# A change to a kernel

A Trainium2 kernel in raw Bass. Each change is traced through the code before it is run; then its result is given, and at the end why.

## The inputs

From the reference program:

~~~python
D_MODEL = 1024
BATCH = 1
SEQ = 256
DEPTH = 2
D_MIX = D_MODEL
SSD_INNER = D_MODEL // 2
SSD_HEAD_DIM = 64
SSD_HEADS = SSD_INNER // SSD_HEAD_DIM
SSD_GROUPS = 2
SSD_HEADS_PER_GROUP = SSD_HEADS // SSD_GROUPS
SSD_STATE = 64
SSD_CONV = 4
SSD_CHUNK = 128
SSD_CONV_DIM = SSD_INNER + 2 * SSD_GROUPS * SSD_STATE
DT_MIN = 0.001
DT_MAX = 0.1
MLA_HEADS = 4
MLA_Q_RANK = D_MODEL // 4
MLA_KV_RANK = D_MODEL // 8
MLA_NOPE = 64
MLA_ROPE = 32
MLA_V = 64
MLA_OUT = MLA_HEADS * MLA_V
MLA_SCALE = (MLA_NOPE + MLA_ROPE) ** -0.5
MLA_Q_BLOCK = 128
ROPE_THETA = 10000.0
GM_GROUPS = 4
GM_GROUP_DIM = 64
GM_WIDTH = GM_GROUPS * GM_GROUP_DIM
GM_CHUNK = 128
IN_SIZES = (SSD_INNER, SSD_INNER, SSD_GROUPS * SSD_STATE, SSD_GROUPS * SSD_STATE, SSD_HEADS,
            MLA_Q_RANK, MLA_KV_RANK, MLA_ROPE, GM_WIDTH, GM_WIDTH)
D_IN = sum(IN_SIZES)
D_FF = 2816
N_EXPERTS = 8
TOP_K = 2
DN_ALPHA = (2 * DEPTH) ** 0.25
DN_BETA = (8 * DEPTH) ** -0.25
LN_EPS = 1e-5
RMS_EPS = 1e-6
def setup_inputs(seed=0):
    out = dict(first_inputs(seed))
    for name, value in second_inputs(seed + 1).items():
        if name != "x":
            out[name + "_2"] = value
    return out
def setup_inputs(seed=0):
    import zlib
    import numpy as np
    out = dict(_drawn_inputs(seed))
    spreads = {}
    factors = {'ssd_conv_b': 3.813,
     'ssd_d': 4.956,
     'ssd_norm_w': 4.964,
     'mla_q_norm': 8.0,
     'mla_kv_norm': 8.0,
     'gm_ln_g': 8.0,
     'gm_ln_b': 8.0,
     'b_mod_2': 3.017,
     'norm_mix_2': 8.0,
     'moba_q_norm_2': 8.0,
     'moba_k_norm_2': 8.0,
     'moba_out_norm_2': 8.0,
     'diff_q_norm_2': 8.0,
     'diff_k_norm_2': 8.0,
     'diff_lambda_2': 4.617,
     'diff_subln_2': 8.0,
     'norm_ffn_2': 7.094}
    for name, (base, spread) in spreads.items():
        noise = np.random.default_rng([zlib.crc32(name.encode()), seed]).standard_normal(out[name].shape)
        drawn = base * np.exp(spread * noise) if base else spread * noise
        out[name] = __import__('jax').numpy.asarray(drawn.astype(out[name].dtype))
    for name, factor in factors.items():
        out[name] = (out[name] * factor).astype(out[name].dtype)
    return out
~~~

## The kernel

This version passes the check below. Parts that the changes do not touch are left out, as marked.

~~~python
from contextlib import ExitStack, nullcontext
import concourse.bass as bass
from concourse import mybir
# ... lines 4 to 10 stand in the diff
ALPHA = (2 * 2) ** 0.25
LAM_INIT = [0.2, 0.35550906759096926]
# ... lines 13 to 18 left out
C_ID, C_TRI, C_MASK, C_SM, C_IOTA, C_ROPE, C_INV, C_ONE = 0, 128, 256, 640, 768, 896, 960, 968
C_ALL = 1096
# ... lines 21 to 28 left out
    def last(self):
        return self.sem, self.n
class Counting:
    def wait_ge(self, sem, value):
        return self
    def then_inc(self, sem, by):
        return self
# ... lines 36 to 54 left out
        before, self.held[b] = self.held[b], key
        self.of_key[key] = self.tiles[b]
        return self.tiles[b], before
    def of(self, *key):
        return self.of_key.get(key, self.tiles[0])
def hybrid_kernel(nc, a, out):
    ctx = ExitStack()
    with ctx:
        def sb(name, shape, dt=F32):
            return ctx.enter_context(nc.sbuf_tensor(name, shape, dt))
# ... lines 65 to 67 left out
        def spaced(at=AT):
# ... lines 69 to 82 left out
        hA, hl = sb_over("hA", [128, 8, 256], "hl")
        hh = sb("hh", [128, 8, 256], F32R)
        spaced()
        XN, xl = sb_over("XN", [128, 2, 1024], "xl")
        YT, yl = sb_over("YT", [128, 8, 256], "yl")
        PT, PTr = sb_over("PT", [128, 4304], "PTr")
        YK = sb("YK", [128, 2, 1024])
        spaced()
        at_qk = (nc.sbuf_base + 31) // 32 * 32
        QK = sb("QK", [128, 4, 4, 256])
# ... lines 93 to 96 left out
        cols = sb("cols", [128, 8, 16])
        cst = sb("cst", [128, C_ALL])
# ... lines 99 to 105 left out
        small = sb("small", [128, 2, 24])
# ... lines 107 to 123 left out
        st = sb("st", [128, 256])
        pos = sb("pos", [128, 2], I32)
# ... lines 126 to 131 stand in the diff
        flag = sb("flag", [128, 1], I32)
        sstat = sb("sstat", [128, 96])
        lam = sb("lam", [128, 2])
        le = sb("le", [128, 4])
        bank = [ctx.enter_context(nc.psum_tensor(f"bank{i}", [128, 512], F32)) for i in range(8)]
        Y = [bank[0:2], bank[2:4]]
        R = Banks(bank[4:8])
        R2 = Banks(bank[1:4])
        ident = cst[:, C_ID:C_ID + 128]
# ... lines 141 to 144 left out
        iota = cst[:, C_IOTA:C_IOTA + 128]
        rope1 = cst[:, C_ROPE:C_ROPE + 64].rearrange("p (t c) -> p t c", t=2)
        inv2 = cst[:, C_INV:C_INV + 8]
        ones = cst[:, C_ONE:C_ONE + 128]
        zc = PT[:, 0:1024].rearrange("p (t c) -> p t c", t=2)
        P1 = PT[:, 1024:2896].rearrange("p (t c) -> p t c", t=2)
        QKf = QK[:, :, :, :].rearrange("p a b c -> p (a b c)")
# ... lines 152 to 188 left out
        yh, ylo = PTr[:, 1536:2560], PTr[:, 2560:3584]
# ... lines 190 to 200 stand in the diff
            return [e for e in (2 * p - 1, 2 * p) if 0 <= e < 8]
        lg, eq, ix, o1, o2 = (sstat[:, 16 * i:16 * i + 16].rearrange("p (t c) -> p t c", t=2) for i in range(5))
        picked, posm = (st2[:, 16 * i:16 * i + 16].rearrange("p (t c) -> p t c", t=2) for i in range(2))
        rv1, rv2, ri1 = (sstat[:, 80 + 2 * i:82 + 2 * i] for i in range(3))
        columns, column = {}, [0]
        def stat(n, *name):
            if name not in columns:
                if column[0] + n > 256:
                    column[0] = 0
                columns[name] = st[:, column[0]:column[0] + n]
                column[0] += n
            return columns[name]
        def bc(v, shape):
            return v.to_broadcast(shape)
# ... lines 215 to 233 left out
        def krows(w):
            return w.rearrange("(k p) c -> p k c", p=128)
# ... lines 236 to 268 left out
        def weave(main, extra, lead=2, tail=1):
# ... lines 270 to 303 left out
                             mods((5, 2), (6, 0), (6, 1), (6, 2), (7, 0), (7, 1), (7, 2)) if l == 0 else []))
# ... lines 305 to 311 stand in the diff
               ("wout2", 0, 1), ("ffn2", 0, "w2", 10), ("wout2", 1, 1), ("ffn2", 1, "w2", 10)]
        sums = {}
# ... lines 314 to 344 left out
        main, many, few = Signals("main"), Signals("many"), Signals("few")
        s_acc, s_pool, s_drain = signal("acc"), signal("pool"), [signal("drain_" + e) for e in ("pe", "act", "dve")]
        s_ring = [signal(f"ring{i}", 16) for i in range(NS)]
        s_c2, s_cst, s_x, s_pa, s_pb, s_pd, s_sm, s_ang = (signal(n, 16) for n in ("c2", "cst", "x", "pa", "pb", "pd", "sm", "ang"))
# ... lines 349 to 354 left out
        def at(*name):
            if counting[0]:
                return main.act.sem, 0
            return when[name]
# ... lines 359 to 386 left out
        def tensor_program(pe):
            R.start()
            def psum(*key):
                ps, before = R.take(key)
                if before is not None:
                    pe.wait_ge(*at("free", *before))
                return ps
# ... lines 394 to 406 left out
            def busy(n, *free, ps=None):
                ps = ps or Y[0][0]
# ... lines 409 to 415 stand in the diff
                R.of_key["sum", m, j] = ps
# ... lines 417 to 447 left out
            def together(m):
                ps = psum("together", m)
                for j in range(2):
                    pe.wait_ge(*at("acc", m, j))
                    for i in range(8):
                        x = pe.matmul(ps[:, 8 * j + i:8 * j + i + 128], sums_at(m, j)[0][:, 128 * i:128 * i + 128], ones, start=True, stop=True)
                x.then_inc(*main.small(("sum", m, 0), ("sum", m, 1)))
            def summed(place):
                for m, j in sums.get(place, []):
# ... lines 457 to 459 left out
                    if j < 2:
# ... lines 461 to 464 left out
                        x.then_inc(*main.small(("sum", m, j)))
                    else:
                        pe.wait_ge(*at("acc", m, j))
                        for h in range(2):
# ... lines 469 to 475 stand in the diff
                        pe.wait_ge(*at(*name))
                    for kk in steps:
                        if t and kk == 2 and second_half:
                            pe.wait_ge(*at(*second_half))
                        if t == 0:
                            ban[kk] = psum(*key, kk)
                        for i in range(2):
# ... lines 483 to 489 stand in the diff
                    pe.wait_ge(*at("y", name, l, i))
# ... lines 491 to 637 left out
            def mixer1(l, m):
# ... lines 639 to 797 left out
                gate_block(1)
# ... lines 799 to 810 stand in the diff
                differences(1)
# ... lines 812 to 835 left out
            def mixer2(l, m):
# ... lines 837 to 920 left out
                to_features((*M, "yT"), YK, [[(*M, "moba", 0)]] * 2, (0,))
# ... lines 922 to 939 stand in the diff
                pe.matmul(ps[:, 0:8], tri, picked[:, 0, :], start=True, stop=True)
                for c, first in ((8, tri), (16, ones)):
# ... lines 942 to 957 stand in the diff
                s = few
                def gather(p, q):
# ... lines 960 to 979 left out
                def turn(G):
                    ps = psum("u", G)
                    pe.wait_ge(*at("few", "u", G))
                    for c in range(2 * len(results_of(G % 6))):
                        x = pe.transpose(ps[:, 128 * c:128 * c + 128], U[:, 128 * c:128 * c + 128], ident)
                    x.then_inc(*s.turn(("few", "u turned", G)))
                def up(G, n):
                    e, g = divmod(G, 6)
                    ps, steps, c = psum("up", G, n), 8 // len(halves_of(g)), 256 * len(results_of(g))
                    for k in halves_of(g):
# ... lines 990 to 997 stand in the diff
                            if kc == 3 and n == "w1" and G:
                                turn(G - 1)
# ... lines 1000 to 1072 left out
            together(2)
            to_features(("h", 2), XN, [[("xn", 2, 0)], [("xn", 2, 1, 0)]], second_half=("xn", 2, 1, 1))
# ... lines 1075 to 1086 stand in the diff
            with pe.If(n > 128):
# ... lines 1088 to 1139 left out
        def scalar_program(act):
# ... lines 1141 to 1158 left out
            def summed(place):
                for m, j in sums.get(place, []):
                    if j == 2:
                        for h in range(2):
                            act.wait_ge(*at("gatesum", m, h))
                            if h == 0 and m >= NG:
                                act.wait_ge(*at("r", m - NG, 1, 1))
                            ps = R2.of("gatesum", 0, h) if m == 0 else R.of("gatesum", m, h)
                            act.activation(gate[m % NG][:, 512 * h:512 * h + 512], ps[:, :], ACT.Identity, bias=(ones[:, 0:1] if m < 4 else 0.0)).then_inc(
                                *main.act(("gate", m, h), ("free", "gatesum", m, h)))
            def roots_next():
                if "roots" in roots:
                    act.wait_ge(*roots["roots"])
                act.activation(warm[:, :], ones[:, 0:1], ACT.Sqrt).then_inc(*main.act())
                roots["roots"] = main.act.last()
            def together(m):
                if m in TOGETHER:
                    act.wait_ge(*at("sum", m, 1))
                    act.activation(both[:, :], R.of("together", m)[:, 0:16], ACT.Copy).then_inc(*main.act(("sums", m), ("free", "together", m)))
            def layer_norm(i):
                roots_next()
                for t in range(2):
                    mv = stat(4, "ln", i)[:, 2 * t:2 * t + 2]
# ... lines 1182 to 1187 left out
            def rms_rows(m, ready):
                roots_next()
                ss = stat(4, "rms", m)
                for t in range(2):
                    for h in range(2):
                        c, v = slice(512 * h, 512 * h + 512), ss[:, 2 * t + h:2 * t + h + 1]
                        act.wait_ge(*at(*ready(t, h)))
                        act.activation(XN[:, t, c], X[:, t, c], ACT.Square, accum_out=v).then_inc(*main.act())
                        act.wait_ge(*main.act.last())
                        if h == 0:
                            act.activation(v, v, ACT.Identity, bias=eps[:, 1:2], scale=1.0 / 1024).then_inc(*main.act())
                        else:
                            act.wait_ge(*main.act.last())
                            act.activation(v, v, ACT.Sqrt, bias=ss[:, 2 * t:2 * t + 1], scale=1.0 / 1024).then_inc(*main.act(("rms", m, t, "sd")))
                    if t == 0:
# ... lines 1203 to 1209 stand in the diff
                        act.wait_ge(*at("cols", m, 1))
                    ps = R.of("h", m, odd)
# ... lines 1212 to 1221 stand in the diff
                        act.wait_ge(*at(*M, "yT", "turned", kk))
                        ps = R.of(*M, "yT", kk)
# ... lines 1224 to 1228 left out
                    else:
                        act.wait_ge(*at(*M, "yT", 2 * kk + 1))
                    act.activation(hh[:, 2 * kk:2 * kk + 2, :], YT[:, 2 * kk:2 * kk + 2, :], ACT.Copy).then_inc(*main.act((*M, "yh", kk)))
# ... lines 1232 to 1287 left out
            def mixer1(l, m):
# ... lines 1289 to 1400 left out
                def scale(kc):
# ... lines 1402 to 1410 left out
                latents()
# ... lines 1412 to 1417 stand in the diff
                    feature_gates(c0)
# ... lines 1419 to 1451 left out
            def mixer2(l, m):
# ... lines 1453 to 1550 left out
                mixed(M, range(1), scale)
                sd((*M, "moba", 1), stat(8, *M, "moba ss", 1))
# ... lines 1553 to 1570 stand in the diff
                def rows_of(p, q, es):
                    ps = R.of("gather", p, q)
                    act.wait_ge(*at("few", "gathered", p, q))
# ... lines 1574 to 1597 left out
                def turn(G):
                    c = 256 * len(results_of(G % 6))
                    act.wait_ge(*at("few", "u turned", G))
                    if G >= 2:
                        act.wait_ge(*at("few", "down", G - 2))
                    act.activation(uhf[:, 512 * (G % 2):512 * (G % 2) + c], R.of("u", G)[:, 0:c], ACT.Copy).then_inc(*s.act(("few", "uh", G)))
# ... lines 1604 to 1647 left out
            def rows(tile, landed, r0, src):
                act.dma_start(tile[r0:r0 + src.shape[0], 0:src.shape[1]], src).then_inc(*landed)
# ... lines 1650 to 1672 left out
            act.wait_ge(*at("lambda sums"))
# ... lines 1674 to 1680 left out
            layer_norm(2)
# ... lines 1682 to 1694 stand in the diff
            with act.If(n > 128):
# ... lines 1696 to 1717 left out
        def vector_program(dve):
# ... lines 1719 to 1721 left out
            def settled():
                dve.wait_ge(*vec.last())
# ... lines 1724 to 1741 left out
                    dve.tensor_copy(cols[:, 0, 0:8], ps).then_inc(*vec(("cols", 0, 0)))
# ... lines 1743 to 1746 left out
                dve.scalar_tensor_tensor(cols[:, 0, 8:16], ps, 1.0, pD[:, 0:8], ALU.add, ALU.mult).then_inc(*vec(("cols", 0, 1)))
# ... lines 1748 to 1759 left out
            def together(m):
                for j in range(2):
                    while ("mod", m, j, 3) in mods_left:
                        gemv(mods_left.pop(0))
                dve.wait_ge(*at("sums", m))
                for j in range(2):
                    columns_of(m, j, both[:, 8 * j:8 * j + 8])
# ... lines 1767 to 1796 left out
                dve.tensor_scalar(ss, ss, 1.0 / n, eps, ALU.mult, ALU.add).then_inc(*vec((*name, "var")))
                dve.wait_ge(*at(*name, "sd"))
                dve.reciprocal(ss, ss).then_inc(*vec())
            def statistics(i, t, h, src, ready):
                dve.wait_ge(*at(*ready))
                dve.bn_stats(stat(12, "ln bs", i, t)[:, 6 * h:6 * h + 6], src[:, t, 512 * h:512 * h + 512]).then_inc(*vec())
            def spread(i, t):
                mv = stat(4, "ln", i).rearrange("p (t c) -> p t c", t=2)
                settled()
                dve.bn_aggr(mv[:, t, :], stat(12, "ln bs", i, t)).then_inc(*vec(("ln", i, t, "var")))
            def root_of(i, t):
                mv = stat(4, "ln", i).rearrange("p (t c) -> p t c", t=2)
# ... lines 1809 to 1812 left out
            def offset(i):
                mv = root_of(i, 0)
                dve.scalar_tensor_tensor(stat(1, "ln offset", i), mv[:, 0, 0:1], -1.0, mv[:, 0, 1:2], ALU.mult, ALU.mult).then_inc(*vec(("ln", i, 0, "offset")))
            def normalized(i, t, src):
                mv = root_of(i, t)
# ... lines 1818 to 1821 left out
            def layer_rows(i, rows, tiles=range(2), s=main):
                dve.wait_ge(*at("ln rows", i))
                for t in tiles:
                    dve.wait_ge(*at("xn", i, t))
                    dve.tensor_tensor(X[:, t, :], XN[:, t, :], rows[:, 0, :], ALU.mult).then_inc(*s.vec())
                    dve.wait_ge(*s.vec.last())
                    dve.tensor_tensor(X[:, t, :], X[:, t, :], rows[:, 1, :], ALU.add).then_inc(*s.vec(("x", i, t)))
            def root(m, t):
                v = stat(4, "rms", m)[:, 2 * t + 1:2 * t + 2]
                dve.wait_ge(*at("rms", m, t, "sd"))
                dve.reciprocal(v, v).then_inc(*vec(("rms", m, t, "root")))
                return v
            def scaled(m):
                v = root(m, 1)
                settled()
# ... lines 1837 to 1843 stand in the diff
                    ps = R.of("h", m, kk)
# ... lines 1845 to 1855 stand in the diff
                        dve.wait_ge(*at(*M, "yT", "turned", kk))
                        ps = R.of(*M, "yT", kk)
                        for i in range(2):
                            x = evac(YT[:, 2 * kk + i, :], ps[:, 256 * i:256 * i + 256])
                            x.then_inc(*vec((*M, "yT", 2 * kk + i), ("free", *M, "yT", kk)))
                    z = slice(2 * kk, 2 * kk + 2)
                    dve.wait_ge(*at(*M, "yh", kk))
                    dve.tensor_tensor(yl[:, z, :], YT[:, z, :], hh[:, z, :].bitcast(F32), ALU.subtract).then_inc(*vec(("y", name, l, kk)))
            def residual(m, t, h, y_of, ready, s=main):
# ... lines 1865 to 1875 left out
            def boundary(m, y_of, ready):
                for t in range(2):
                    for h in range(2):
                        residual(m, t, h, y_of, ready)
                        statistics(m + 1, t, h, XN, ("r", m, t, h))
                        if t == 1 and h == 0:
                            offset(m + 1)
                    spread(m + 1, t)
                normalized(m + 1, 1, XN)
# ... lines 1885 to 1988 left out
            def mixer1(l, m):
# ... lines 1990 to 2160 left out
                def late_features():
# ... lines 2162 to 2164 left out
                    x.then_inc(*vec(("y", "wout", l, 2), ("free", *M, "yT", 2)))
# ... lines 2166 to 2170 left out
                layer_rows(m, rows1, (1,))
# ... lines 2172 to 2181 stand in the diff
                block("win", 1792)
# ... lines 2183 to 2238 left out
                    def b8(v):
                        return bc(v.unsqueeze(2), [128, 2, 8, 8])
# ... lines 2241 to 2320 left out
            def router():
                def b8(v):
                    return bc(v.unsqueeze(2), [128, 2, 8])
                io = bc(iota8.unsqueeze(1), [128, 2, 8])
                def top(vm, oh):
                    settled()
                    dve.tensor_reduce(vm, lg, AXX, ALU.max).then_inc(*vec())
                    settled()
                    dve.tensor_tensor(eq, lg, b8(vm), ALU.not_equal).then_inc(*vec())
                    settled()
                    dve.scalar_tensor_tensor(ix, eq, 64.0, io, ALU.mult, ALU.add).then_inc(*vec())
                    settled()
# ... lines 2333 to 2362 stand in the diff
                dve.reciprocal(rv1, rv1).then_inc(*vec())
                settled()
                dve.tensor_tensor(rv2, rv2, rv1, ALU.mult).then_inc(*vec())
                settled()
                dve.tensor_tensor(o1, o1, b8(rv1), ALU.mult)
                dve.tensor_tensor(o2, o2, b8(rv2), ALU.mult).then_inc(*vec())
                settled()
# ... lines 2370 to 2386 stand in the diff
                        residual(3, t, h, lambda t, h: YK[:, t, 512 * h:512 * h + 512], lambda t, h: [("many", 7, "kept", t, h)], many)
            def moe_picked():
# ... lines 2389 to 2395 stand in the diff
                        for t in range(2):
                            x = dve.tensor_scalar(ga_S[:, p % 2, t, pair_of(e)[1], :], iota, posm[:, t, e:e + 1], None, ALU.is_equal)
                    x.then_inc(*s.vec(("few", "S", p)))
                def rows_of(p, q, es):
                    dve.wait_ge(*at("few", "gathered", p, q))
# ... lines 2401 to 2411 left out
                    dve.tensor_tensor(hgl[e % 3][:, z, :], hg[e % 3][:, z, :], hgh[e % 3][:, z, :].bitcast(F32), ALU.subtract).then_inc(*s.vec(("few", "hg", e, "low", half)))
# ... lines 2413 to 2416 left out
                        dve.tensor_tensor(ylo[:, z], Y[e % 2][h][:, :], yh[:, z].bitcast(F32), ALU.subtract).then_inc(*s.vec(("few", "y", e, h)))
                def turn(G):
                    c = 256 * len(results_of(G % 6))
                    z = slice(512 * (G % 2), 512 * (G % 2) + c)
                    dve.wait_ge(*at("few", "uh", G))
                    dve.tensor_tensor(ulf[:, z], R.of("u", G)[:, 0:c], uhf[:, z].bitcast(F32), ALU.subtract).then_inc(
                        *s.vec(("few", "uT", G), ("free", "u", G)))
                def group(G):
# ... lines 2425 to 2432 left out
                        low_rows(e + 1, 0)
# ... lines 2434 to 2446 stand in the diff
                    dve.wait_ge(*at("few", "silu", G))
# ... lines 2448 to 2523 left out
            boundary(1, sums_in, lambda t, h: [("main", "ffn", 0, "result", t, h)])
            together(2)
# ... lines 2526 to 2539 stand in the diff
                moe_all()
# ... lines 2541 to 2580 left out
        def gpsimd_program(pool):
# ... lines 2582 to 2652 left out
            def lambdas():
                pool.wait_ge(*at("lambda exp"))
                for l in range(2):
                    pool.tensor_tensor(lam[:, l:l + 1], le[:, 2 * l + 1:2 * l + 2], le[:, 2 * l:2 * l + 1], ALU.subtract).then_inc(*s_pool())
                    pool.wait_ge(*s_pool.last())
                    pool.tensor_scalar(lam[:, l:l + 1], lam[:, l:l + 1], -LAM_INIT[l], None, ALU.add).then_inc(*s_pool(("lambda", l)))
            def after_mixer1(l):
# ... lines 2660 to 2662 left out
                pool.wait_ge(*at("Y", "wout", l, 1, 1))
                ln_rows(2 * l + 2, YTr if l else rows1, a["post_ln_g"][l, 1], a["post_ln_b"][l, 1])
# ... lines 2665 to 2670 stand in the diff
            for l in range(2):
# ... lines 2672 to 2675 left out
            for l in range(2):
                row(small[:, l, 0:8], a["ssd_dt_bias"][l], s_sm())
                row(small[:, l, 8:16], a["ssd_a_log"][l], s_sm())
# ... lines 2679 to 2685 stand in the diff
            edges(0)
# ... lines 2687 to 2697 left out
            bias(2, 0, 1, 2)
# ... lines 2699 to 2704 stand in the diff
            bias(6, 0, 1, 2)
            bias(7, 0, 1, 2)
        def sync_program(sp):
            def load(s, n):
                key, parts = plan[n]
# ... lines 2710 to 2722 left out
            def rows(tile, landed, r0, src):
                sp.dma_start(tile[r0:r0 + src.shape[0], 0:src.shape[1]], src).then_inc(*landed)
# ... lines 2725 to 2819 left out
~~~

## The check

Each version is built for the chip and then run in the instruction-level simulator with its race detector on. The run must end, and the outputs must be finite and agree with the reference within bounds. A version can fail by a data race, a semaphore race, a deadlock, NaN or inf, wrong values, a read of memory that it has not written, or a refusal by the build. The simulator fills memory that was never written with NaN and refuses most reads of bytes that still belong to an earlier tile.

## Change 1, to the kernel above

~~~diff
--- before.py
+++ after.py
@@ -4,7 +4,6 @@
 F32 = mybir.dt.float32
 I32 = mybir.dt.int32
 F32R = mybir.dt.float32r
-KEEP, WIDE = mybir.dt.bfloat16, 256
 ALU = mybir.AluOpType
 ACT = mybir.ActivationFunctionType
 AXX = mybir.AxisListType.X
@@ -126,6 +125,9 @@
         rp2 = sb("rp2", [128, 2, 2, 8])
         mlaw = sb("mlaw", [128, 1280])
         rtr = sb("rtr", [128, 8, 8])
+        rtm = sb("rtm", [128, 2, 8, 8])
+        rsum = sb("rsum", [128, 16])
+        rall = sb("rall", [128, 16])
         eps = sb("eps", [128, 2])
         comb = sb("comb", [128, 2, 8])
         st2 = sb("st2", [128, 48])
@@ -190,11 +192,11 @@
         U = PT[:, 3584:4096]
         hAf, hlf = (v[:, :, :].rearrange("p k c -> p (k c)") for v in (hA, hl))
         hT = QKf[:, 2048:4096].rearrange("p (k c) -> p k c", k=8)
+        rT = QKf[:, 2048:4096].rearrange("p (t k c) -> p t k c", t=2, k=8)
         hg = [QKf[:, 1024 * j:1024 * j + 1024].rearrange("p (k s) -> p k s", k=8) for j in range(2)] + [hAf[:, 1024:2048].rearrange("p (k s) -> p k s", k=8)]
         hgl = [hgl2[:, j] for j in range(2)] + [hlf[:, 1024:2048].rearrange("p (k s) -> p k s", k=8)]
         hgh = [hgh2[:, j] for j in range(2)] + [hlf[:, 0:1024].rearrange("p (k s) -> p k s", k=8)]
         xh = hh[:, :, :].rearrange("p (t k) c -> p t (k c)", t=2)
-        lgT = PT[0:8, 3584:3840]
         def pair_of(e):
             return (e + 1) // 2, (e + 1) % 2
         def experts_of(p):
@@ -305,7 +307,7 @@
         split = [key for key, _ in plan if key[0] != "mod" and key not in WHOLE]
         turn_of = {key: i for i, key in enumerate(split)}
         moe0, moe1 = turn_of["moe", 0, "w1", 0, 0], turn_of["moe", 7, "w2", 10]
-        EARLY = 2
+        EARLY = 3
         STAGE = [("win", 0, 1536), ("ffn", 0, "w1", 0, 1), ("win", 1, 1536), ("moe", 0, "w1", 0, 0),
                  ("win2", 0, 7), ("ffn2", 0, "w1", 0, 1), ("win2", 1, 7), ("ffn2", 1, "w1", 0, 1)]
         END = [("wout", 0, 1), ("ffn", 0, "w2", 10), ("wout", 1, 1), ("moe", 0, "w1", 0, 0),
@@ -409,7 +411,7 @@
                 for z in free:
                     pe.wait_ge(*at(*z))
                 for _ in range(n):
-                    pe.matmul(ps[:, :], ones.bitcast(KEEP)[:, 0:128], cst[:, 0:WIDE].bitcast(KEEP), start=True, stop=True)
+                    pe.matmul(ps[:, 0:128], ones, ident, start=True, stop=True)
             def gemv(key):
                 _, m, j, p = key
                 w, ps = ring[where[key] % NS][:, :].rearrange("p (k c) -> p k c", k=2), Y[0][j]
@@ -469,7 +471,7 @@
                             ps = psum("gatesum", m, h)
                             x = pe.matmul(ps[:, :], ones, v[:, 512 * h:512 * h + 512], start=True, stop=True)
                             x.then_inc(*main.small(("gatesum", m, h), ("sum", m, j)))
-            def to_features(key, src, ready, steps=range(4), second_half=None):
+            def to_features(key, src, ready, steps=range(4), second_half=None, s=main):
                 ban = {}
                 for t in range(2):
                     for name in ready[t]:
@@ -483,7 +485,7 @@
                             kc = 2 * kk + i
                             x = pe.transpose(ban[kk][:, 256 * i + 128 * t:256 * i + 128 * t + 128], src[:, t, 128 * kc:128 * kc + 128], ident)
                         if t:
-                            x.then_inc(*main.turn((*key, "turned", kk)))
+                            x.then_inc(*s.turn((*key, "turned", kk)))
             def out_block(name, l, i, y_free, first, tiles):
                 if 0 in tiles:
                     summed(turn_of[name, l, i])
@@ -799,12 +801,16 @@
                 feature_block(768)
                 gate_block(2)
                 latents_turned()
+                if l:
+                    together(3)
                 feature_block(1024)
                 gate_block(3)
                 latents_projected()
                 decays()
                 differences(0)
                 token_block(1792, 256)
+                if l:
+                    router_sums()
                 heads_turned()
                 mla = attention((*M, "mla"), mla_heads(l))
                 next(mla)
@@ -922,18 +928,35 @@
                 out_block("wout2", l, 3, [], False, (1,))
                 to_features((*M, "yT"), YK, [[(*M, "moba", 1)]] * 2, (1,))
                 last_blocks("wout2", l, 0, 1)
+            def router_sums():
+                ps = psum("router sums")
+                pe.wait_ge(*at("router parts"))
+                x = pe.matmul(ps[:, 0:16], ones, rsum[:, :], start=True, stop=True)
+                x.then_inc(*main.small(("router sums",)))
+            def rows_turned(t, half):
+                ps = psum("router rows", t, half)
+                for h in range(half + 1):
+                    pe.wait_ge(*at("r", 2, t, h))
+                for k in range(4):
+                    x = pe.transpose(ps[:, 128 * k:128 * k + 128], XN[:, t, 512 * half + 128 * k:512 * half + 128 * k + 128], ident)
+                x.then_inc(*main.turn(("router rows turned", t, half)))
+            def logits(ps, t, half):
+                pe.wait_ge(*at("router rows", t, half))
+                for k in range(4):
+                    kc = 4 * half + k
+                    x = pe.matmul(ps[:, 8 * t:8 * t + 8], rT[:, t, kc, :], rtm[:, 0, kc, :], start=kc == 0, stop=kc == 7)
+                if t and half:
+                    x.then_inc(*main.small(("router",)))
             def router():
+                rows_turned(0, 0)
+                rows_turned(0, 1)
+                rows_turned(1, 0)
+                rows_turned(1, 1)
                 ps = psum("router")
-                pe.wait_ge(*at("router rows"))
-                for kc in range(8):
-                    pe.wait_ge(*at("hT", 3, kc))
-                    x = pe.matmul(ps[0:8, 0:256], rtr[:, kc, :], hT[:, kc, :], start=kc == 0, stop=kc == 7)
-                x.then_inc(*main.small(("router",)))
-                ps = psum("router turned")
-                pe.wait_ge(*at("router rows made"))
-                for t in range(2):
-                    x = pe.transpose(ps[:, 8 * t:8 * t + 8], lgT[:, 128 * t:128 * t + 128], ident[0:8, 0:8])
-                x.then_inc(*main.turn(("router turned",)))
+                logits(ps, 0, 0)
+                logits(ps, 0, 1)
+                logits(ps, 1, 0)
+                logits(ps, 1, 1)
                 summed((3, "router"))
                 ps = psum("places")
                 pe.wait_ge(*at("picked"))
@@ -942,16 +965,19 @@
                     pe.matmul(ps[:, c:c + 8], first, picked[:, 1, :], start=True, stop=False)
                     x = pe.matmul(ps[:, c:c + 8], ones, picked[:, 0, :], start=False, stop=True)
                 x.then_inc(*main.small(("places",)))
-            def gather_first(half):
-                ps = psum("gather", 0, half)
-                if half == 0:
+            def gather_first(q):
+                ps = psum("gather", 0, q)
+                if q == 0:
+                    for t in range(2):
+                        pe.wait_ge(*at("xn", 3, t))
                     pe.wait_ge(*at("few", "S", 0))
-                for k in range(4):
-                    kc = 4 * half + k
+                for k in range(2):
+                    kc = 2 * q + k
                     for t in range(2):
                         x = pe.matmul(ps[:, 128 * k:128 * k + 128], XN[:, t, 128 * kc:128 * kc + 128], ga_F[:, 0, t, 1, :], start=t == 0, stop=t == 1)
-                x.then_inc(*main.small(("few", "gathered", 0, half)))
+                x.then_inc(*main.small(("few", "gathered", 0, q)))
             def moe_all():
+                to_features(("h", 3), XN, [[], []], s=many)
                 y_free = {("moe", e): [("r", 2, t, h) if e == 0 else ("many", e - 1, "kept", t, h) for t in range(2) for h in range(2)] for e in range(8)}
                 swiglu(many, [("moe", e) for e in range(8)], 3, y_free)
             def moe_picked():
@@ -990,8 +1016,8 @@
                         wh, wl = weights(s, "moe", e, n, g, k)
                         for q in range(steps):
                             kc, z = steps * k + q, slice(c * q, c * q + c)
-                            if n == "w1" and g == 0 and q == 0:
-                                pe.wait_ge(*at("few", "hg", e, "low", k))
+                            if n == "w1" and g == 0 and (q == 0 or e == 0 and q == 2):
+                                pe.wait_ge(*at("few", "hg", e, "low", 2 * k + q // 2 if e == 0 else k))
                             x = product(ps[:, 0:c], hgh[e % 3][:, kc, :], hgl[e % 3][:, kc, :], wh[:, z], wl[:, z], kc == 0, kc == 7)
                             if kc == 3 and steps == 4:
                                 x.then_inc(*s.prod(("use", "few", ("moe", e, n, g, k))))
@@ -1075,12 +1101,9 @@
             busy(2, ("r", 1, 0, 0))
             mixer1(1, 2)
             summed((2, "end"))
-            together(3)
-            to_features(("h", 3), XN, [[("xn", 3, 0)], [("xn", 3, 1, 0)]], second_half=("xn", 3, 1, 1))
-            busy(2, ("r", 2, 0, 0))
             router()
-            gather_first(0)
-            gather_first(1)
+            for q in range(4):
+                gather_first(q)
             pe.wait_ge(*at("flag"))
             n = pe.value_load(flag[0:1, 0:1], min_val=0, max_val=256)
             state = R.i, list(R.held)
@@ -1203,7 +1226,7 @@
                         act.wait_ge(*at("rms", m, 0, "root"))
                         act.activation(XN[:, 0, :], X[:, 0, :], ACT.Copy, scale=ss[:, 1:2]).then_inc(*main.act(("n", m, 0)))
                 together(m)
-            def modulated(m):
+            def modulated(m, s=main):
                 for odd in (1, 3):
                     act.wait_ge(*at("h", m, "turned", odd))
                     if odd == 1:
@@ -1212,10 +1235,10 @@
                     for i in range(2):
                         kc = 2 * odd + i
                         x = act.activation(hT[:, kc, :], ps[:, 256 * i:256 * i + 256], ACT.Identity, bias=cols[:, m, kc:kc + 1], scale=cols[:, m, 8 + kc:9 + kc])
-                        x.then_inc(*main.act(("hT", m, kc), ("free", "h", m, odd)))
+                        x.then_inc(*s.act(("hT", m, kc), ("free", "h", m, odd)))
                 for kk in order_of(m):
                     act.wait_ge(*at("hT", m, 2 * kk + 1))
-                    act.activation(hh[:, 2 * kk:2 * kk + 2, :], hT[:, 2 * kk:2 * kk + 2, :], ACT.Copy).then_inc(*main.act(("hh", m, kk)))
+                    act.activation(hh[:, 2 * kk:2 * kk + 2, :], hT[:, 2 * kk:2 * kk + 2, :], ACT.Copy).then_inc(*s.act(("hh", m, kk)))
             def mixed(M, steps, scale):
                 for kk in steps:
                     if kk < 2:
@@ -1412,6 +1435,8 @@
                 feature_block(512)
                 feature_block(768)
                 latents_turned()
+                if l:
+                    together(3)
                 feature_block(1024)
                 latents_projected()
                 for c0 in (512, 768, 1024):
@@ -1553,18 +1578,41 @@
                 mixed(M, range(1, 2), scale)
                 out_block(0)
                 out_block(1)
+            def router():
+                def rows(t, half):
+                    act.wait_ge(*at("router rows turned", t, half))
+                    act.activation(rT[:, t, 4 * half:4 * half + 4, :], R.of("router rows", t, half)[:, :].rearrange("p (k c) -> p k c", k=4), ACT.Copy).then_inc(
+                        *main.act(("router rows", t, half), ("free", "router rows", t, half)))
+                def root(t):
+                    v = stat(4, "ln", 3)[:, 2 * t + 1:2 * t + 2]
+                    act.wait_ge(*at("ln", 3, t, "var"))
+                    act.activation(v, v, ACT.Sqrt, bias=eps[:, 0:1]).then_inc(*main.act(("ln", 3, t, "sd")))
+                roots_next()
+                root(0)
+                rows(0, 0)
+                rows(0, 1)
+                rows(1, 0)
+                root(1)
+                for t in range(2):
+                    act.wait_ge(*at("router rows turned", t, 1))
+                    act.wait_ge(*at("ln", 3, t, "offset"))
+                    act.activation(XN[:, t, :], XN[:, t, :], ACT.Identity, bias=stat(2, "ln offset", 3)[:, t:t + 1], scale=stat(4, "ln", 3)[:, 2 * t + 1:2 * t + 2]).then_inc(
+                        *main.act(("xn", 3, t)))
             def first_rows():
-                act.wait_ge(*at("few", "gathered", 0, 0))
-                for k in range(4):
-                    x = act.activation(hg[0][:, k, :], R.of("gather", 0, 0)[:, 128 * k:128 * k + 128], ACT.Identity, bias=cols[:, 3, k:k + 1], scale=cols[:, 3, 8 + k:9 + k])
-                x.then_inc(*main.act(("free", "gather", 0, 0)))
-                act.wait_ge(*main.act.last())
-                for half in range(2):
-                    if half:
-                        act.wait_ge(*at("few", "hg", 0, 3))
-                    z = slice(4 * half, 4 * half + 4)
-                    act.activation(hgh[0][:, z, :], hg[0][:, z, :], ACT.Copy).then_inc(*main.act(("few", "hgh", 0, half)))
+                for q in (0, 2):
+                    act.wait_ge(*at("few", "gathered", 0, q))
+                    for k in range(2):
+                        kc = 2 * q + k
+                        x = act.activation(hg[0][:, kc, :], R.of("gather", 0, q)[:, 128 * k:128 * k + 128], ACT.Identity, bias=cols[:, 3, kc:kc + 1], scale=cols[:, 3, 8 + kc:9 + kc])
+                    x.then_inc(*main.act(("free", "gather", 0, q)))
+                    for p in (q, q + 1):
+                        if p == q:
+                            act.wait_ge(*main.act.last())
+                        else:
+                            act.wait_ge(*at("few", "hg", 0, p))
+                        act.activation(hgh[0][:, 2 * p:2 * p + 2, :], hg[0][:, 2 * p:2 * p + 2, :], ACT.Copy).then_inc(*main.act(("few", "hgh", 0, p)))
             def moe_all():
+                modulated(3, many)
                 swiglu(many, *[("moe", e) for e in range(8)])
             def moe_picked():
                 s = few
@@ -1682,13 +1730,13 @@
             modulated(2)
             mixer1(1, 2)
             summed((2, "end"))
-            layer_norm(3)
-            modulated(3)
+            router()
+            high_halves(main, moe0 + 1)
+            summed((3, "router"))
             high_halves(main, moe0 + EARLY - 1)
-            summed((3, "router"))
+            first_rows()
             act.wait_ge(*at("router margins"))
             act.activation(rv2, rv2, ACT.Exp).then_inc(*main.act(("router exp",)))
-            first_rows()
             act.wait_ge(*at("flag"))
             n = act.value_load(flag[0:1, 0:1], min_val=0, max_val=256)
             begun = done[0]
@@ -1837,7 +1885,7 @@
                 for h in range(2):
                     c = slice(512 * h, 512 * h + 512)
                     dve.tensor_scalar(XN[:, 1, c], X[:, 1, c], v, None, ALU.mult).then_inc(*vec(("n", m, 1, h)))
-            def modulated(m):
+            def modulated(m, s=main):
                 for kk in (0, 2):
                     dve.wait_ge(*at("h", m, "turned", kk))
                     dve.wait_ge(*at("cols", m, 1))
@@ -1845,11 +1893,11 @@
                     for i in range(2):
                         kc = 2 * kk + i
                         x = dve.tensor_scalar(hT[:, kc, :], ps[:, 256 * i:256 * i + 256], cols[:, m, 8 + kc:9 + kc], cols[:, m, kc:kc + 1], ALU.mult, ALU.add)
-                        x.then_inc(*vec(("hT", m, kc), ("free", "h", m, kk)))
+                        x.then_inc(*s.vec(("hT", m, kc), ("free", "h", m, kk)))
                 for kk in order_of(m):
                     z = slice(2 * kk, 2 * kk + 2)
                     dve.wait_ge(*at("hh", m, kk))
-                    dve.tensor_tensor(hl[:, z, :], hT[:, z, :], hh[:, z, :].bitcast(F32), ALU.subtract).then_inc(*vec(("h", m, kk)))
+                    dve.tensor_tensor(hl[:, z, :], hT[:, z, :], hh[:, z, :].bitcast(F32), ALU.subtract).then_inc(*s.vec(("h", m, kk)))
             def mixed(M, steps, name, l, evac):
                 for kk in steps:
                     if kk >= 2:
@@ -2172,10 +2220,15 @@
                 feature_block(512)
                 time_steps_after()
                 feature_block(768)
+                if l:
+                    together(3)
+                    router_parts()
                 feature_block(1024)
                 decays()
                 roped()
                 differences(0)
+                if l:
+                    router_sums()
                 mla = attention((*M, "mla"), mla_heads(l), MLA_SCALE)
                 next(mla)
                 differences(1)
@@ -2333,30 +2386,33 @@
                     dve.tensor_reduce(ri1, ix, AXX, ALU.min).then_inc(*vec())
                     settled()
                     dve.tensor_tensor(oh, io, b8(ri1), ALU.is_equal).then_inc(*vec())
+                settled()
+                dve.wait_ge(*at("places' numbers"))
                 dve.wait_ge(*at("router"))
-                dve.tensor_copy(lgT, R.of("router")[0:8, 0:256]).then_inc(*vec(("router rows made",), ("free", "router")))
-                dve.wait_ge(*at("router turned"))
-                dve.tensor_copy(lg, R.of("router turned")[:, 0:16].rearrange("p (t c) -> p t c", t=2)).then_inc(*vec(("free", "router turned")))
+                for t in range(2):
+                    x = dve.scalar_tensor_tensor(lg[:, t, :], R.of("router")[:, 8 * t:8 * t + 8], stat(4, "ln", 3)[:, 2 * t + 1:2 * t + 2], eq[:, t, :], ALU.mult, ALU.add)
+                x.then_inc(*vec(("free", "router")))
                 top(rv1, o1)
                 settled()
                 dve.scalar_tensor_tensor(lg, o1, -3.0e38, lg, ALU.mult, ALU.add).then_inc(*vec())
                 top(rv2, o2)
                 settled()
                 dve.tensor_tensor(picked, o1, o2, ALU.add).then_inc(*vec(("picked",)))
-                layer_rows(3, YK, (1,))
                 settled()
                 ps = R.of("places")
                 dve.wait_ge(*at("places"))
-                dve.tensor_reduce(st2[:, 32:33], ps[:, 16:24], AXX, ALU.max)
-                dve.tensor_tensor(posm, ps[:, 0:16].rearrange("p (t c) -> p t c", t=2), picked, ALU.mult).then_inc(*vec(("free", "places")))
-                settled()
-                dve.tensor_copy(flag[:, :], st2[:, 32:33]).then_inc(*vec(("flag",)))
-                dve.tensor_scalar(posm, posm, 1.0, None, ALU.subtract).then_inc(*vec())
-                dve.tensor_tensor(rv2, rv2, rv1, ALU.subtract).then_inc(*vec(("router margins",)))
+                dve.tensor_tensor(posm, ps[:, 0:16].rearrange("p (t c) -> p t c", t=2), picked, ALU.mult).then_inc(*vec())
                 settled()
                 for t in range(2):
                     x = dve.tensor_scalar(ga_S[:, 0, t, 1, :], iota, posm[:, t, 0:1], None, ALU.is_equal)
                 x.then_inc(*vec(("few", "S", 0)))
+                dve.tensor_reduce(st2[:, 32:33], ps[:, 16:24], AXX, ALU.max).then_inc(*vec(("free", "places")))
+                settled()
+                dve.tensor_copy(flag[:, :], st2[:, 32:33]).then_inc(*vec(("flag",)))
+                dve.tensor_tensor(rv2, rv2, rv1, ALU.subtract).then_inc(*vec(("router margins",)))
+            def gates_of_picked():
+                def b8(v):
+                    return bc(v.unsqueeze(2), [128, 2, 8])
                 dve.wait_ge(*at("router exp"))
                 dve.tensor_scalar(rv1, rv2, 1.0, None, ALU.add).then_inc(*vec())
                 settled()
@@ -2370,17 +2426,52 @@
                 dve.tensor_tensor(comb[:, :, :], o1, o2, ALU.add).then_inc(*vec())
                 settled()
             def first_rows():
-                dve.wait_ge(*at("few", "gathered", 0, 1))
-                for k in range(4):
-                    x = dve.tensor_scalar(hg[0][:, 4 + k, :], R.of("gather", 0, 1)[:, 128 * k:128 * k + 128], cols[:, 3, 12 + k:13 + k], cols[:, 3, 4 + k:5 + k], ALU.mult, ALU.add)
-                x.then_inc(*vec(("free", "gather", 0, 1), ("few", "hg", 0, 3)))
+                for q in (1, 3):
+                    dve.wait_ge(*at("few", "gathered", 0, q))
+                    for k in range(2):
+                        kc = 2 * q + k
+                        x = dve.tensor_scalar(hg[0][:, kc, :], R.of("gather", 0, q)[:, 128 * k:128 * k + 128], cols[:, 3, 8 + kc:9 + kc], cols[:, 3, kc:kc + 1], ALU.mult, ALU.add)
+                    x.then_inc(*vec(("few", "hg", 0, q), ("free", "gather", 0, q)))
+                    settled()
+                    for p in (q - 1, q):
+                        z = slice(2 * p, 2 * p + 2)
+                        dve.wait_ge(*at("few", "hgh", 0, p))
+                        dve.tensor_tensor(hgl[0][:, z, :], hg[0][:, z, :], hgh[0][:, z, :].bitcast(F32), ALU.subtract).then_inc(*vec(("few", "hg", 0, "low", p)))
+            def router_parts():
+                dve.wait_ge(*at("router rows landed"))
+                dve.wait_ge(*at("cols", 3, 1))
+                for i, c in ((0, 8), (1, 0)):
+                    x = dve.tensor_tensor(rtm[:, i], rtr[:, :, :], bc(cols[:, 3, c:c + 8].unsqueeze(2), [128, 8, 8]), ALU.mult)
+                x.then_inc(*vec())
                 settled()
-                for half in range(2):
-                    z = slice(4 * half, 4 * half + 4)
-                    dve.wait_ge(*at("few", "hgh", 0, half))
-                    dve.tensor_tensor(hgl[0][:, z, :], hg[0][:, z, :], hgh[0][:, z, :].bitcast(F32), ALU.subtract).then_inc(*vec(("few", "hg", 0, "low", half)))
+                dve.tensor_reduce(rsum[:, :].rearrange("p (i e) -> p i e", i=2), rtm[:, :, :, :].rearrange("p i k e -> p i e k"), AXX, ALU.add).then_inc(*vec(("router parts",)))
+            def router_sums():
+                dve.wait_ge(*at("router sums"))
+                dve.tensor_copy(rall[:, :], R.of("router sums")[:, 0:16]).then_inc(*vec(("free", "router sums")))
+            def to_router():
+                def shifted(t):
+                    mv = stat(4, "ln", 3)
+                    dve.wait_ge(*at("ln", 3, t, "sd"))
+                    dve.reciprocal(mv[:, 2 * t + 1:2 * t + 2], mv[:, 2 * t + 1:2 * t + 2]).then_inc(*vec())
+                    settled()
+                    off = stat(2, "ln offset", 3)[:, t:t + 1]
+                    dve.scalar_tensor_tensor(off, mv[:, 2 * t:2 * t + 1], -1.0, mv[:, 2 * t + 1:2 * t + 2], ALU.mult, ALU.mult).then_inc(*vec(("ln", 3, t, "offset")))
+                    settled()
+                    dve.scalar_tensor_tensor(eq[:, t, :], rall[:, 0:8], off, rall[:, 8:16], ALU.mult, ALU.add).then_inc(*vec())
+                for t in range(2):
+                    for h in range(2):
+                        residual(2, t, h, sums_in, lambda t, h: [("Y", "wout", 1, t, h)])
+                        statistics(3, t, h, XN, ("r", 2, t, h))
+                        if t == 1 and h == 0:
+                            shifted(0)
+                    spread(3, t)
+                dve.wait_ge(*at("router rows turned", 1, 1))
+                dve.tensor_copy(rT[:, 1, 4:8, :], R.of("router rows", 1, 1)[:, :].rearrange("p (k c) -> p k c", k=4)).then_inc(
+                    *vec(("router rows", 1, 1), ("free", "router rows", 1, 1)))
+                shifted(1)
             def moe_all():
-                layer_rows(3, YK, (0,), many)
+                modulated(3, many)
+                layer_rows(3, YK, (0, 1), many)
                 swiglu(many, *[("moe", e) for e in range(8)])
                 for t in range(2):
                     for h in range(2):
@@ -2389,7 +2480,7 @@
                 s = few
                 def places(p):
                     if p >= 2:
-                        dve.wait_ge(*at("few", "gathered", p - 2, 1 if p == 2 else 3))
+                        dve.wait_ge(*at("few", "gathered", p - 2, 3))
                     for e in experts_of(p):
                         if p >= 2 and e > 3:
                             dve.wait_ge(*at("few", "S turned", e - 4))
@@ -2434,13 +2525,13 @@
                     low_halves(s, feeds(s, ("moe", e, "w1", g, halves_of(g)[-1])))
                     if g == 1 and e:
                         results(e - 1)
-                    if G == 1:
-                        layer_rows(3, YK, (0,), few)
+                    if G in (1, 4):
+                        layer_rows(3, YK, (G // 4,), few)
                     if e == 7 and g in (4, 5):
                         weighed(g - 4)
                     if G == 2:
                         dve.wait_ge(*at("few", "xh"))
-                        dve.wait_ge(*at("few", "gathered", 0, 1))
+                        dve.wait_ge(*at("few", "gathered", 0, 3))
                         dve.tensor_tensor(xl[:, :, :], XN[:, :, :], xh.bitcast(F32), ALU.subtract).then_inc(*s.vec(("few", "xl")))
                     low_halves(s, feeds(s, ("moe", e, "w3", g, 0)))
                     low_halves(s, feeds(s, ("moe", e, "w3", g, halves_of(g)[-1])))
@@ -2526,14 +2617,12 @@
             modulated(2)
             mixer1(1, 2)
             summed((2, "end"))
-            boundary(2, sums_in, lambda t, h: [("Y", "wout", 1, t, h)])
-            together(3)
-            modulated(3)
+            to_router()
             router()
             summed((3, "router"))
+            first_rows()
             low_halves(main, moe0 + EARLY - 1)
-            first_rows()
-            settled()
+            gates_of_picked()
             n = dve.value_load(flag[0:1, 0:1], min_val=0, max_val=256)
             begun, summed_up = done[0], (list(mods_left), s_acc.n)
             with dve.If(n > 128):
@@ -2665,6 +2754,8 @@
             for z, v in ((0, 1e-5), (1, 1e-6)):
                 x = pool.memset(eps[:, z:z + 1], v)
             x.then_inc(*s_pool(("eps",)))
+            pool.wait_ge(*at("cst"))
+            pool.tensor_scalar(iota, iota, 1.0, None, ALU.add).then_inc(*s_pool(("places' numbers",)))
             bias(0, 0, 1, 2)
             pool.wait_ge(*at("arrived", 1))
             pool.dma_start(pos[:, :], a["positions_2"][0].rearrange("(t p) -> p t", p=128), allow_slow_non_contiguous=True).then_inc(*s_ang())
@@ -2679,7 +2770,7 @@
                 row(small[:, l, 16:24], a["ssd_d"][l], s_sm())
                 for j, nm in enumerate(("moba_q_norm_2", "moba_k_norm_2", "diff_q_norm_2", "diff_k_norm_2")):
                     row(nrm[:, l, j, :], a[nm][l], s_sm())
-            pool.dma_start(rtr[:, :, :], krows(a["moe_router"][0])).then_inc(*s_sm(("small",), ("router rows",)))
+            pool.dma_start(rtr[:, :, :], krows(a["moe_router"][0])).then_inc(*s_sm(("small",), ("router rows landed",)))
             spatial_rows(0)
             latent_weights(0)
             bias(1, 0, 1)
@@ -2699,6 +2790,7 @@
             bias(3, 0, 1, 2)
             edges(1)
             after_mixer1(1)
+            pool.wait_ge(*at("few", "hg", 0, 3))
             bias(4, 2)
             bias(5, 0, 1, 2)
             pool.wait_ge(*at("h", 5, 1))
~~~

### Trace

1. Hunks in order.
- `KEEP, WIDE` go; `busy` now issues fp32 128-column products into `ps[:, 0:128]`.
- New SBUF: `rtm` 512 B, `rsum` 64 B, `rall` 64 B per partition. `rT` views `QKf[:, 2048:4096]`; `lgT` goes.
- `EARLY` goes from 2 to 3.
- `to_features` and `modulated` take a signal set `s`.
- `together(3)`, `router_parts` and `router_sums` move into mixer 1 of layer 1.
- PE router: raw rows are transposed into `rT`, and logits come from the scaled weights.
- `gather_first` becomes four quarters; `moe_all` now forms h itself; `up` has finer waits.
- ACT: `router`, `first_rows`; XN is normalised in place by ACT.
- DVE: `to_router`, new logits, 1-based places, `gates_of_picked`, `router_parts`.
- `layer_rows(3, YK, (1,))` leaves `router`. In `group` it is called at G = 1 for tile 0 and at G = 4 for tile 1.
- Pool: `iota` gains 1; new waits; `router rows landed`.

2. Does the logit algebra hold? The old value was W·((r·s+o)·scale+shift), with s the reciprocal root. Now `rtm[:, 0]` = W·scale (c = 8) and `rtm[:, 1]` = W·shift (c = 0). The sum over k and over partitions (the ones product) gives `rall[:, 0:8]` and `rall[:, 8:16]`. `shifted` sets `off` = -mean·s and `eq` = rall0·off + rall1. `lg` = logit·s + `eq`. The two expressions are equal. `shifted(1)` writes `eq[:, 1]`, then `router` starts with `settled()` before reading it. This closes.

3. Are the two router groups in one bank safe? Column group 0:8 runs kc 0..7 with start at kc 0 and stop at 7. Group 8:16 starts only after that. The Trainium skill's PSUM page says a later `first_mm` clears bits, not data, and group 0 adds nothing more. It closes there.

4. Do the R banks recycle? The four `router rows` keys take four banks. `router` reuses the bank of (0,0), freed by ACT; two `gatesum` keys of `summed((3, "router"))` take those of (0,1) and (1,0), and `places` that of (1,1), freed by DVE. Gather 0 takes `router`, freed by the `lg` ops; gathers 1 and 2 take the two `gatesum` banks, freed by ACT. Gather 3 takes `places`, freed by the reduce that follows S. Each release depends on nothing later in PE's queue. No cycle appears here.

5. Is raw XN normalised too soon? ACT waits for `("router rows turned", t, 1)`. PE issued half 0 before it, and matmuls complete in program order by the TensorE page. ACT also waits for `("ln", 3, t, "offset")`, which follows bn_aggr and so the bn_stats reads. For t = 1 the DVE evacuates R's (1,1) and then calls `shifted(1)`; ACT has issued `root(1)` before its wait. `gather_first(0)` waits for both `("xn", 3, t)`. Ordered.

6. Places: formerly posm = place·picked - 1 against 0-based iota; now place·picked against iota + 1. An unpicked token gives 0, and iota starts at 1, so there is no match. `at("places' numbers")` orders pool's write before the DVE reads. If `iota8` shares these columns, both min and is_equal shift together. Another printed reader of iota, in `places`, compares it with the same posm.

7. First rows, quarter by quarter. q = 0: ACT writes kc 0,1 and `hgh` p = 0. DVE writes kc 2,3 for q = 1, and ACT then copies p = 1. DVE subtracts p = 0 and 1. The same holds for q = 2,3 with kc 4..7. `up` with e = 0, g = 0, k = 0 waits low 0 at q = 0 and low 1 at q = 2; for k = 1 it waits low 2 and low 3. All four are signalled.

8. Could pool's `at("few", "hg", 0, 3)` before `bias(4, 2)` form a cycle? DVE reaches that signal after `summed((3, "router"))`. Which modulation products that place holds is in omitted lines, so this stays open and carries no verdict.

9. New SBUF is 640 B in total; the sum cannot be formed. `rT` overlays the QK upper half, used earlier by mixer 1. PE transposes for `rT` come after its `r 2` waits, which follow the output blocks. No printed line shows a later reader of what mixer 1 left there.

10. The moved `layer_rows`. It computes `X[:, t, :]` = `XN[:, t, :]`·rows[0] + rows[1], so XN tile t must still be the normalised tile. The old code ran tile 1 in `router` and tile 0 at G = 1. In the new `group`, the lines stand in this order:
`if G in (1, 4): layer_rows(3, YK, (G // 4,), few)`
`if G == 2: ... dve.tensor_tensor(xl[:, :, :], XN[:, :, :], xh.bitcast(F32), ALU.subtract)`.
G = 1 does tile 0. G = 2 writes all of xl. G = 4 does tile 1, reading XN after xl was written.

11. Is xl the same memory as XN? `XN, xl = sb_over("XN", [128, 2, 1024], "xl")` makes both from one shape, as with `PT, PTr` and `YT, yl`. The body of `sb_over` is omitted, but the uses tell. Slot 2 has `hg` in `hAf[:, 1024:2048]`, `hgl` in `hlf[:, 1024:2048]` and `hgh` in `hlf[:, 0:1024]`: the high part is kept off exactly the columns hg uses in hA, while the low part replaces hg in place. `yh, ylo` in PTr likewise avoid `U = PT[:, 3584:4096]`. So the second name is an F32R view of the same bytes.

12. Consequence: after G = 2, `XN[:, 1, :]` holds x - xh, the small rounding remainder. At G = 4, X tile 1 becomes remainder·gain + bias, not the layer-normed rows. The wait `at("xn", 3, 1)` was met long before and does not protect the value. Both accesses are on DVE with semaphore waits between, PE only reads xl, and the bytes are written and finite, so no race or NaN detector has cause to fire. Tokens 128..255 then lose their residual stream before the closing `weighed` sums.

13. Is that branch taken? `pe.If(n > 128)` selects `moe_all`; otherwise the picked path runs. With 256 tokens, top 2 of 8 experts, the mean count is 64, so a maximum above 128 is unlikely. `moe_all` does both tiles before anything overwrites XN, but it is the unlikely branch.

14. Weighing: the router algebra, iota and quarters close on printed lines; pool's added wait is open. The overwrite of XN through xl at G = 2 before the tile 1 read at G = 4 is met on every schedule of the picked path. The forecast is finite outputs that are wrong for the second token tile, with the aliasing inferred from usage as the remaining doubt.

Verdict before the run: it gives wrong values (chance of passing: 12 in 100).

### Result

The version read memory that it had not written, or went out of bounds.

~~~text
RuntimeError: Attempt to read data for sbuf tensor XN (id: 27) accessed memory that's potentially conflicting with
  - xl_56 (line 65, 
~~~

## Trying a fix

Steps 10 to 12 found it. The refused tensor `XN` is the `layer_rows` operand at G = 4; `xl_56` is its alias, written at G = 2. The message is cut after "(line 65, ". Tile 1 must be read before that write, as tile 0 is.

~~~diff
--- before.py
+++ after.py
@@ -2526,6 +2526,6 @@
                     if g == 1 and e:
                         results(e - 1)
-                    if G in (1, 4):
-                        layer_rows(3, YK, (G // 4,), few)
+                    if G in (1, 2):
+                        layer_rows(3, YK, (G - 1,), few)
                     if e == 7 and g in (4, 5):
                         weighed(g - 4)
~~~

At G = 2 the call stands above the `xl` write, and `layer_rows` waits for its product, the only read of `XN`, before the add. Tile 1 is therefore consumed while `XN` is valid, and the move adds no cross-engine wait. The refused read comes late, so the router, quarters and pool wait have probably run already. What remains is wrong values or a hidden fault in the unprinted later layers, which weighs little. Chance of passing: 86 in 100.

The patched version passed the check.

The pass confirms that moving the tile 1 call from G = 4 to G = 2 removes the refused read; the patched version was not run on a chip. The patch cures the fault and adds no cross-engine wait. It gives up the change's later place for tile 1 and keeps the rest of the change. Calling `layer_rows(3, YK, (0, 1), few)` at G = 1 would also precede the `xl` write.

## Why change 1 failed

The rule comes from the check: most reads of bytes that still belong to an earlier tile are refused. Before the change, tile 1 was read in `router` and tile 0 at G = 1, both ahead of the `xl` write. A chip would be harmed, though this was not run: if `xl` lies byte for byte on `XN`, as step 11 infers with the body of `sb_over` left out, `X[:, 1, :]` would be built from the remainder `XN - xh`, giving finite wrong values for the second token tile.

The trace in hindsight. Steps 10 and 11 found the overwrite and the aliasing, so the cause was reached. Step 11 is wrong only in calling `xl` a view: the message names `xl_56` as a tensor of its own that conflicts with `XN`, and that is why the simulator can tell the two apart. Step 12 then went wrong on the kind of failure: "the bytes are written and finite, so no race or NaN detector has cause to fire". It weighed two detectors and left out the third, which the check states: the simulator "refuses most reads of bytes that still belong to an earlier tile". That refusal stops the run before any output is compared. Step 14 carried the slip into its forecast of finite wrong outputs.

Step 8 left pool's added `at("few", "hg", 0, 3)` open as a possible cycle. The patched version keeps that wait and passed, so no deadlock lay there.

To carry over. When a change moves a read later in a kernel that overlays two names on the same bytes, look for a write under the other name between the old place and the new one. If there is one on the bytes that the read takes, and they are not written again under the first name before it, expect this simulator to refuse most such reads rather than to report wrong values.
